# Modulation sums of the adaLN projection on the tensor engine, split into four groups and interleaved with the prologue's transposes

A Trainium2 kernel in raw Bass, reviewed for correctness before it was run.

## The reference

~~~python
import jax, jax.numpy as jnp
from jax import lax
import numpy as np
D_MODEL = 1024
BATCH = 1
SEQ = 1024
DEPTH = 1
DEC_BATCH = 8
DEC_SEQ = 1
PAST_LEN = 4096
PAGE_SIZE = 128
N_HEADS = 8
HEAD_DIM = 64
ATT_DIM = N_HEADS * HEAD_DIM
CONV_DIM = D_MODEL - ATT_DIM
CONV_GROUPS = 8
CONV_WIDTH = 3
Q_BLOCK = 128
EPS = 1e-6
SB_BIAS_INIT = -8.0
PROJ_WIDTHS = (CONV_DIM, CONV_DIM, CONV_DIM, CONV_DIM, ATT_DIM, ATT_DIM, ATT_DIM, ATT_DIM)
PROJ_DIM = 4 * CONV_DIM + 4 * ATT_DIM
kernel_name = "hymba_shortconv_stickbreaking_decode_step"
def _rmsnorm(x, g):
    xf = x.astype(jnp.float32)
    y = xf * lax.rsqrt(jnp.mean(xf * xf, axis=-1, keepdims=True) + EPS)
    return (y * g.astype(jnp.float32)).astype(x.dtype)
def _split_points():
    pts, acc = [], 0
    for w in PROJ_WIDTHS[:-1]:
        acc += w
        pts.append(acc)
    return pts
def _stick_breaking(q, k, v, b_sb, q_pos, k_pos):
    z = jnp.einsum('bqhd,bkhd->bhqk', q, k).astype(jnp.float32) * (HEAD_DIM ** -0.5)
    z = z + b_sb.astype(jnp.float32)[None, :, None, None]
    mask = k_pos[None, :] < q_pos[:, None]
    log_keep = jnp.where(mask, jax.nn.log_sigmoid(-z), 0.0)
    after = lax.cumsum(log_keep, axis=3, reverse=True) - log_keep
    a = jnp.where(mask, jnp.exp(jax.nn.log_sigmoid(z) + after), 0.0)
    return jnp.einsum('bhqk,bkhd->bqhd', a.astype(v.dtype), v)
def _prompt_attend(q, k, v, b_sb):
    B, S, H, Dh = q.shape
    nb = S // Q_BLOCK
    qb = q.reshape(B, nb, Q_BLOCK, H, Dh).transpose(1, 0, 2, 3, 4)
    k_pos = jnp.arange(S, dtype=jnp.int32)
    def block(args):
        q_blk, i = args
        q_pos = i * Q_BLOCK + jnp.arange(Q_BLOCK, dtype=jnp.int32)
        return _stick_breaking(q_blk, k, v, b_sb, q_pos, k_pos)
    o = lax.map(block, (qb, jnp.arange(nb, dtype=jnp.int32)))
    return o.transpose(1, 0, 2, 3, 4).reshape(B, S, H, Dh)
def _sample_attend(q, k, v, b_sb, pool_k, pool_v, page_table):
    Bd, L, H, Dh = q.shape
    past = page_table.shape[1] * pool_k.shape[1]
    past_k = pool_k[page_table].reshape(Bd, past, H, Dh)
    past_v = pool_v[page_table].reshape(Bd, past, H, Dh)
    kk = jnp.concatenate([past_k, k], axis=1)
    vv = jnp.concatenate([past_v, v], axis=1)
    q_pos = past + jnp.arange(L, dtype=jnp.int32)
    k_pos = jnp.arange(past + L, dtype=jnp.int32)
    return _stick_breaking(q, kk, vv, b_sb, q_pos, k_pos)
def _mixer_layer(x, c, conv_prev, attend, w_ada, b_ada, g_pre, w_in, conv_w,
                 g_conv, b_sb, g_attn, w_out, g_post):
    Bsz, L, _ = x.shape
    shift, scale, gate = jnp.split(jax.nn.silu(c) @ w_ada + b_ada, 3, axis=-1)
    h = _rmsnorm(x, g_pre) * (1 + scale[:, None]) + shift[:, None]
    p = h @ w_in
    hc, bc, cc, gc, q, k, v, ga = jnp.split(p, _split_points(), axis=-1)
    u = cc * hc
    u_pad = jnp.concatenate([conv_prev.astype(u.dtype), u], axis=1)
    conv_y = sum(conv_w[i] * u_pad[:, i:i + L] for i in range(CONV_WIDTH))
    new_conv = u_pad[:, L:]
    ya = _rmsnorm(bc * conv_y, g_conv) * jax.nn.silu(gc)
    q = q.reshape(Bsz, L, N_HEADS, HEAD_DIM)
    k = k.reshape(Bsz, L, N_HEADS, HEAD_DIM)
    v = v.reshape(Bsz, L, N_HEADS, HEAD_DIM)
    o = attend(q, k, v, b_sb).reshape(Bsz, L, ATT_DIM)
    yb = _rmsnorm(o, g_attn) * jax.nn.silu(ga)
    m = jnp.concatenate([ya, yb], axis=-1) @ w_out
    y = x + gate[:, None] * _rmsnorm(m, g_post)
    return y, k, v, new_conv
def setup_inputs(seed: int = 0) -> dict:
    key = jax.random.key(seed)
    ks = jax.random.split(key, 20)
    n_pages = PAST_LEN // PAGE_SIZE
    n_used = DEC_BATCH * n_pages
    n_pool = n_used + max(1, n_used // 4)
    f32 = jnp.float32
    D = D_MODEL
    page_table = jax.random.permutation(ks[0], n_pool)[:n_used].reshape(DEC_BATCH, n_pages).astype(jnp.int32)
    return {
        "x_prompt": jax.random.normal(ks[1], (BATCH, SEQ, D), f32),
        "x_sample": jax.random.normal(ks[2], (DEC_BATCH, DEC_SEQ, D), f32),
        "c_prompt": jax.random.normal(ks[3], (BATCH, D), f32),
        "c_sample": jax.random.normal(ks[4], (DEC_BATCH, D), f32),
        "cache_k": jax.random.normal(ks[5], (DEPTH, n_pool, PAGE_SIZE, N_HEADS, HEAD_DIM), f32),
        "cache_v": jax.random.normal(ks[6], (DEPTH, n_pool, PAGE_SIZE, N_HEADS, HEAD_DIM), f32),
        "state_conv": jax.random.normal(ks[7], (DEPTH, DEC_BATCH, CONV_WIDTH - 1, CONV_DIM), f32),
        "page_table": page_table,
        "w_ada": jax.random.normal(ks[8], (DEPTH, D, 3 * D), f32) * (0.5 * D ** -0.5),
        "b_ada": jax.random.normal(ks[9], (DEPTH, 3 * D), f32) * 0.02,
        "g_pre": 1.0 + 0.01 * jax.random.normal(ks[10], (DEPTH, D), f32),
        "w_in": jax.random.normal(ks[11], (DEPTH, D, PROJ_DIM), f32) * D ** -0.5,
        "conv_w": jax.random.normal(ks[12], (DEPTH, CONV_WIDTH, CONV_DIM), f32) * CONV_WIDTH ** -0.5,
        "g_conv": 1.0 + 0.01 * jax.random.normal(ks[13], (DEPTH, CONV_DIM), f32),
        "b_sb": SB_BIAS_INIT + 0.1 * jax.random.normal(ks[17], (DEPTH, N_HEADS), f32),
        "g_attn": 1.0 + 0.01 * jax.random.normal(ks[14], (DEPTH, ATT_DIM), f32),
        "w_out": jax.random.normal(ks[15], (DEPTH, CONV_DIM + ATT_DIM, D), f32) * (CONV_DIM + ATT_DIM) ** -0.5,
        "g_post": 1.0 + 0.01 * jax.random.normal(ks[16], (DEPTH, D), f32),
    }
def reference(x_prompt, x_sample, c_prompt, c_sample, cache_k, cache_v, state_conv,
              page_table, w_ada, b_ada, g_pre, w_in, conv_w, g_conv, b_sb, g_attn, w_out, g_post):
    xp, xs = x_prompt, x_sample
    kp_l, vp_l, cp_l, ks_l, vs_l, cs_l = [], [], [], [], [], []
    for l in range(DEPTH):
        weights = (w_ada[l], b_ada[l], g_pre[l], w_in[l], conv_w[l], g_conv[l],
                   b_sb[l], g_attn[l], w_out[l], g_post[l])
        conv0 = jnp.zeros((xp.shape[0], CONV_WIDTH - 1, CONV_DIM), xp.dtype)
        xp, kp, vp, cp = _mixer_layer(xp, c_prompt, conv0, _prompt_attend, *weights)
        pool_k, pool_v = cache_k[l], cache_v[l]
        attend_s = lambda q, k, v, b, pk=pool_k, pv=pool_v: _sample_attend(q, k, v, b, pk, pv, page_table)
        xs, ksn, vsn, csn = _mixer_layer(xs, c_sample, state_conv[l], attend_s, *weights)
        kp_l.append(kp); vp_l.append(vp); cp_l.append(cp)
        ks_l.append(ksn); vs_l.append(vsn); cs_l.append(csn)
    return (xp, xs, jnp.stack(kp_l), jnp.stack(vp_l), jnp.stack(cp_l),
            jnp.stack(ks_l), jnp.stack(vs_l), jnp.stack(cs_l))
_drawn_inputs = setup_inputs
def setup_inputs(seed=0):
    import zlib
    import numpy as np
    out = dict(_drawn_inputs(seed))
    spreads = {}
    factors = {'g_pre': 4.568, 'g_conv': 8.0, 'b_sb': 7.991, 'g_attn': 8.0, 'g_post': 8.0}
    for name, (base, spread) in spreads.items():
        noise = np.random.default_rng([zlib.crc32(name.encode()), seed]).standard_normal(out[name].shape)
        drawn = base * np.exp(spread * noise) if base else spread * noise
        out[name] = __import__('jax').numpy.asarray(drawn.astype(out[name].dtype))
    for name, factor in factors.items():
        out[name] = (out[name] * factor).astype(out[name].dtype)
    return out
~~~

## The kernel before

This version passed the check below.

Parts that the change does not touch are left out, as marked.

~~~python
from contextlib import ExitStack
import concourse.bass as bass
from concourse import mybir
F32 = mybir.dt.float32
BF16 = mybir.dt.bfloat16
F32R = mybir.dt.float32r
I32 = mybir.dt.int32
ALU = mybir.AluOpType
ACT = mybir.ActivationFunctionType
AX_X = mybir.AxisListType.X
P = 128
D = 1024
KT = D // P
SEQ = 1024
TT = SEQ // P
NB = 8
NT = SEQ + NB
NTP = SEQ + 32
CH = NT // 3
HALF = 512
GROUPS = HALF // P
HD = 64
NH = 8
QC = 512
PAGES = 32
NPAIR = PAGES // 2
NQUAD = PAGES // 4
EPS = 1e-6
CLAMP = 40.0
HIDE = -2.0 ** 100
ADA_AT = (8, 16)
OUT_UNITS = 2 * TT
WO_ORDER = [0, 4, 1, 5, 2, 6, 3, 7]
LAST_QUADS = (1, 3, 5, 7, 8, 9)
LAST_PV = 10
SAMPLE_AT = OUT_UNITS - 3
POOL_CONSTS = 9
SLOTS = 32
ACT_SET = "natural_log_exp_and_others"
Q_, K_, V_, GC_, GA_, HC_, CC_, BC_ = range(8)
PART = [4, 5, 6, 3, 7, 0, 2, 1]
PJ = 6
MS = 5
M_KN0, M_KN1, M_KNS, M_CUM0, M_CUM1 = range(MS)
PARTS = [(t, 0, t + 1) for t in range(4)]
for t in range(4, TT):
    PARTS += [(t, t - 3, 4), (t, 0, t - 3)]
UNITS = [(t, b0, nb, h) for t, b0, nb in PARTS for h in range(2)]
NU = len(UNITS)
CARRIED = [u for u, (t, b0, nb, h) in enumerate(UNITS) if t >= 4 and b0 == 0]
CARRIES = [u for u, (t, b0, nb, h) in enumerate(UNITS) if b0 > 0]
R_BA, R_GP, R_CW, R_GC, R_GA, NPAR = 0, 16, 24, 36, 40, 44
LINKS = 8
HB = NT // 2
SC = HB // 2
SLABS = ((0, 1), (0, 3), (1, 2))
PIECES = {"open": (((0, 1, range(0, 2)),), ((0, 1, range(2, 4)),), ((0, 5, range(0, 2)),), ((0, 5, range(2, 4)),)),
# ... lines 58 to 61 left out
EARLY = ((), (1, 5), (2, 6), (3, 7, 11), (4, 15), (12, 16), (13, 17))
GATING_AT = {0: 0, 1: 1, 2: 2, 4: 3, 5: 4, 6: 5}
def first_col(u):
    return QC - P * UNITS[u][2]
def pairs_at(slot):
    if slot < 6:
        return (2 * slot, 2 * slot + 1)
    late = [s for s in range(6, SLOTS) if s < 10 or s % 2 or s % 4 == 0]
    return (12 + late.index(slot),) if slot in late else ()
def pieces_at(u):
    i = u // 2
    step, chunk = ("open", "mid")[i] if i < 2 else i % 3, 2 + i // 3
    return [[(chunk + back, j, ks) for back, j, ks in piece] for piece in PIECES[step][2 * (u % 2):2 * (u % 2) + 2]]
def quad_of(slot):
    for parity, slots in ((1, (0, 3, 6, 8, 10, 12, 14, 16)), (0, (20, 22, 24, 26, 28, 30, 32, 33))):
        if slot in slots:
            return parity, slots.index(slot)
    return 0, None
def stick_breaking_mixer(nc, x_prompt, x_sample, c_prompt, c_sample, cache_k, cache_v, state_conv,
                         page_table, w_ada, b_ada, g_pre, w_in, conv_w, g_conv, b_sb, g_attn, w_out,
# ... lines 82 to 84 left out
    with ctx:
        ctx.enter_context(nc.allow_non_contiguous_dma(reason="per-channel rows of 512 bytes"))
        def sb(name, shape, dt=F32):
            return ctx.enter_context(nc.sbuf_tensor(name, shape, dt))
        def sem(name):
            return ctx.enter_context(nc.semaphore(name))
# ... lines 91 to 129 left out
        ident = sb("ident", [P, P])
        e32 = sb("e32", [P, 32])
        ntri = sb("ntri", [P, P], F32R)
        nones = sb("nones", [P, P], F32R)
# ... lines 134 to 149 left out
        def ada_at(n):
            return {0: (0, 1), 1: (1, 1), 2: (2, 1), 3: (1, 2), 4: (0, 2), 5: (1, 3), 7: (1, 4)}[n]
        xy = xT4[:, 0:TT * D].rearrange("p (t d) -> p t d", t=TT)
        yT = xy
# ... lines 154 to 161 left out
        q_rows = nc.dram_tensor("q_rows", (NB, HALF), F32, kind="Internal").ap()
        gp_row = nc.dram_tensor("gp_row", (1, D), F32, kind="Internal").ap()
        y_parts = nc.dram_tensor("y_parts", (2, GROUPS - 1, P, SEQ), F32, kind="Internal").ap()
        ps = ctx.enter_context(nc.psum_tensor("ps", [P, 8, HALF], F32))
        Z, OB, PJB, DB, MB = 0, 3, 4, 6, 7
        BX, BV, BY = PJB, PJB + 1, MB
        BANK = {1: BX, 2: BX, 5: BV, 3: BV, 6: BY, 7: BY, 4: BY}
# ... lines 169 to 179 left out
        x_scaled = sem("x_scaled"); xT_full = sem("xT_full")
        xT_act = sem("xT_act"); xT_dve = sem("xT_dve"); xT_sdve = sem("xT_sdve")
        ada_ps = sem("ada_ps"); ada_copied = sem("ada_copied")
        mod_ps = sem("mod_ps"); h_ready = sem("h_ready")
        qs_ps = sem("qs_ps"); qs_copied = sem("qs_copied")
        gate_ps = sem("gate_ps"); gate_step = sem("gate_step"); ssa_zero = sem("ssa_zero")
# ... lines 186 to 231 left out
        def wo(k):
            early = {WO_ORDER[0]: qT[:, :], WO_ORDER[1]: kT[:, 0:D],
# ... lines 234 to 236 left out
                     WO_ORDER[5]: rise[:, :, :].rearrange("p h c -> p (h c)")[:, 0:D]}
            return early.get(k, hT[:, k, 0:D])
        def ma(t):
            return (gcb if t % 2 else gab)[:, 0:D]
        def mm_(t):
            return (hcb if t % 2 else bcb)[:, 0:D]
        sA, sB = prod[0:NB, 0, :], prod[0:NB, 1, :]
        def yo(t):
            return (ub if t % 2 else oT)[:, 0:D]
        def tmp_s(b, k):
            return tmp[:, 192 + 32 * b + 8 * k:200 + 32 * b + 8 * k]
        def ada_cols(lo, n):
            return adaA[:, lo:lo + n] if lo < 2048 else adaB[:, lo - 2048:lo - 2048 + n]
        w_v = w_in.rearrange("a (k p) (s g c) -> s g p (a k) c", p=P, s=8, g=GROUPS)
        N_SMALL = 9
# ... lines 252 to 256 left out
        def _(sp_e):
            def bcast(ap, n):
                return ap.to_broadcast([P, n])
            ada_v = w_ada.rearrange("a (k p) (n c) -> n p (a k) c", p=P, c=HALF)
            x_v = x_prompt.rearrange("b (h t p) d -> h p (b t) d", p=P, h=2)
            ADA_FREE = {3: 2, 4: 1, 5: 4, 7: 5}
# ... lines 263 to 285 left out
            def pair_numbers(seq, r):
                _, numbers = nc.values_load_multi_w_load_instructions(
                    pages[0:1, bass.ds(seq * PAGES + (PAGES - 2 - r), 2)], engines=[mybir.EngineType.SP],
                    min_val=0, max_val=cache_k.shape[1] - 1)
                return numbers
            def load_pair(dst, cache, numbers, full):
                for j in range(2):
# ... lines 293 to 309 left out
            def body(g, first, last):
# ... lines 311 to 348 left out
                if not last:
                    for rr in range(2):
                        load_v(2 * g + 1, rr, 16 * g + 7)
            run_groups(sp_e, body, last_differs=True)
            def last_values(rrs):
                for rr in rrs:
# ... lines 355 to 413 left out
        def _(pool):
# ... lines 415 to 475 left out
            def body(g, first, last):
# ... lines 477 to 507 left out
                if not last:
                    weight_sum(g + 1, 0, 1)
            run_groups(pool, body, last_differs=True)
            pool.wait_ge(ss_var, 1)
            pool.tensor_tensor(rs[:, 0:16], ss[:, 0:16], half[:, 0:16], ALU.pow).then_inc(ss_rstd, 1)
# ... lines 513 to 523 left out
        def _(act):
# ... lines 525 to 558 left out
            def ada_copy(n):
                act.wait_ge(ada_ps, n + 1)
                run(ada_cols(HALF * n, HALF), ps[:, PJB + n % 2, :], ACT.Copy, ada_copied)
            for n in range(2):
                ada_copy(n)
# ... lines 564 to 573 left out
            def gate_strips(n):
                act.wait_ge(ada_ps, 5 + n)
                run(ada_cols(HALF * (4 + n), HALF), ps[:, DB, :], ACT.Copy, ada_copied)
            def load_w(g, part, slot):
                act.dma_start(wsl[:, slot, :, :], w_v[PART[part]][bass.ds(g, 1)].rearrange("a p k c -> (a p) k c"))\
# ... lines 579 to 701 left out
            def body(g, first, last):
# ... lines 703 to 765 left out
                decode_a(g, 1, first)
            run_groups(act, body, last_differs=True)
            squares(GROUPS - 1, 0)
            squares(GROUPS - 1, 1)
# ... lines 770 to 795 left out
        def _(v):
# ... lines 797 to 812 left out
            v.wait_ge(pool_const, POOL_CONSTS)
            v.tensor_reduce(e32[:, :], ident[:, :].rearrange("p (a i) -> p i a", a=4), AX_X, ALU.add)\
                .then_inc(dve_const, 1)
            v.tensor_copy(ntri[:, :], tri).then_inc(dve_const, 1)
# ... lines 817 to 822 left out
            v.wait_ge(cT_full, 1)
            v.tensor_copy(cT[:, :, 0:9], ps[:, MB, 0:9 * KT].rearrange("p (k c) -> p k c", k=KT)).then_inc(cT_copied, 1)
            v.wait_ge(par_full, 1)
            v.tensor_copy(par[:, :], ps[:, DB, 0:NPAR]).then_inc(par_copied, 1)
# ... lines 827 to 839 left out
            v.wait_ge(xT_full, 2 * KT + 1)
            v.tensor_copy(hT[:, :, SEQ:NT], ps[:, MB, 128:128 + NB * KT].rearrange("p (k b) -> p k b", k=KT))\
                .then_inc(xT_sdve, 1)
            v.wait_ge(mod_ps, 1)
            mps = ps[:, MB, 256:256 + 9 * 2 * KT].rearrange("p (k c) -> p k c", c=9)
            link(v.tensor_tensor(mods[:, :, :], mps, par[:, R_BA:R_BA + 16].unsqueeze(2).to_broadcast([P, 16, 9]), ALU.add))
            link(v.tensor_scalar(mods[:, KT:, :], mods[:, KT:, :], 1.0, None, ALU.add))
            link(v.tensor_tensor(mods[:, KT:, :], mods[:, KT:, :],
                                 par[:, R_GP:R_GP + 8].unsqueeze(2).to_broadcast([P, KT, 9]), ALU.mult))
            v.wait_ge(xT_act, KT)
            v.wait_ge(xT_sdve, 1)
            link(v.tensor_tensor(hT[:, :, SEQ:NT], hT[:, :, SEQ:NT], mods[:, KT:, 1:9], ALU.mult))
            v.tensor_tensor(hT[:, :, SEQ:NT], hT[:, :, SEQ:NT], mods[:, 0:KT, 1:9], ALU.add).then_inc(h_ready, 1)
# ... lines 853 to 858 left out
            PRO = links[0]
# ... lines 860 to 904 left out
            def body(g, first, last):
# ... lines 906 to 919 left out
                def own_heads(parity):
                    seq = 2 * g - parity
                    v.wait_ge(v_used, NQUAD * (seq + 1))
                    v.tensor_tensor(om[:, :].rearrange("p (h d) -> p h d", h=NH),
                                    ps[:, DB, :].rearrange("p (h d) -> p h d", h=NH),
                                    e32[:, 0:NH].unsqueeze(2).to_broadcast([P, NH, HD]), ALU.mult).then_inc(d_om, 1)
                def own_heads_copy(parity):
                    seq = 2 * g - parity
# ... lines 928 to 1016 left out
                v.tensor_scalar(zc[:, u % 3, lo:QC], ps[:, Z + u % 3, 0:QC - lo],
                                bsb[:, bass.ds(2 * g + h, 1)], CLAMP, ALU.add, ALU.min).then_inc(zc_ready, 1)
            def log_weights(g, u, first):
                h = UNITS[u][3]
                lo, par_ = first_col(u), u % 2
                back = lambda ap: ap[:, ::-1]
                v.wait_ge(rise_ready, NU * g + u + 1)
                v.wait_ge(ln_done, NU * g + u + 1)
                start, sums = 0.0, ps[:, Z + u % 3, 0:QC - lo]
                if u in CARRIED:
                    v.wait_ge(carry_ready, len(CARRIED) * g + CARRIED.index(u) + 1)
                    start = carry[:, h:h + 1]
                v.tensor_tensor_scan(back(sums), back(rise[:, par_, lo + 1:QC + 1]), back(sums),
                                     start, ALU.add, ALU.add).then_inc(scan_done, 1)
                v.wait_ge(scan_done, NU * g + u + 1)
                if u in CARRIES:
                    v.tensor_scalar(carry[:, h:h + 1], sums[:, 0:1], rise[:, par_, 0:1], None, ALU.add)\
                        .then_inc(carry_ready, 1)
                v.tensor_tensor(zc[:, u % 3, lo:QC], zc[:, u % 3, lo:QC], sums, ALU.subtract)\
                    .then_inc(lw_ready, 1)
            def out_copy(g):
                v.wait_ge(pv_done, NU * (g + 1))
                v.wait_ge(o_free, g + 1)
                v.tensor_copy(oT[:, QC:2 * QC], ps[:, OB, :]).then_inc(ob_ready, 1)
                v.wait_ge(ob_ready, g + 1)
            run_groups(v, body)
            for step in range(6):
                gating(GROUPS - 1, step, True)
            links[0] = 0
            base = PRO + GROUPS * LINKS
            def lk(ins):
                link(ins, base)
            v.wait_ge(ss_ps, 1)
            v.tensor_scalar(ss[:, 0:16], ps[:, MB, 0:16], 1.0 / HALF, EPS, ALU.mult, ALU.add).then_inc(ss_var, 1)
            def last_sequence():
                v.wait_ge(v_used, NQUAD * NB)
                v.tensor_tensor(om[:, :].rearrange("p (h d) -> p h d", h=NH), ps[:, DB, :].rearrange("p (h d) -> p h d", h=NH),
                                e32[:, 0:NH].unsqueeze(2).to_broadcast([P, NH, HD]), ALU.mult).then_inc(d_om, 1)
            def decode_rows():
                v.wait_ge(d_oT, NB)
                v.tensor_copy(osT[:, :, NB - 1:NB], ps[:, DB, 0:GROUPS].unsqueeze(2)).then_inc(d_free, 1)
                v.wait_ge(d_free, NB)
                blk = lambda k: tmp[:, 32 * k:32 * k + 32].rearrange("p (g b) -> p g b", g=GROUPS)
                chan = lambda row: par[:, row:row + GROUPS].unsqueeze(2).to_broadcast([P, GROUPS, NB])
                lk(v.tensor_tensor(blk(2), stT[:, :, :, 0], chan(R_CW), ALU.mult))
                lk(v.tensor_tensor(blk(4), stT[:, :, :, 1], chan(R_CW + 4), ALU.mult))
                lk(v.tensor_tensor(blk(2), blk(2), blk(4), ALU.add))
                lk(v.tensor_tensor(blk(4), samp[:, 0], chan(R_CW + 8), ALU.mult))
                lk(v.tensor_tensor(blk(2), blk(2), blk(4), ALU.add))
                lk(v.tensor_tensor(blk(2), blk(2), samp[:, 1], ALU.mult))
                v.tensor_copy(blk(3), osT[:, :, :]).then_inc(e_w, 1)
                v.wait_ge(e_w, 1)
                lk(v.tensor_tensor(blk(4), blk(2), chan(R_GC), ALU.mult))
                lk(v.tensor_tensor(blk(5), blk(3), chan(R_GA), ALU.mult))
                v.tensor_tensor(blk(6), blk(4), samp[:, 2], ALU.mult).then_inc(e_ysT, 1)
                v.tensor_tensor(blk(7), blk(5), samp[:, 3], ALU.mult).then_inc(e_ysT, 1)
                v.wait_ge(conv_ps, 1)
                lk(v.tensor_copy(om[0:NB, :], ps[0:NB, DB, :]))
                v.tensor_copy(qb[0:2, 0, :], ps[0:2, MB, :]).then_inc(conv_sb, 1)
            def decode_mean():
                v.wait_ge(ss_ps, 2)
                v.tensor_scalar(ss[0:NB, 16:18], ps[0:NB, MB, 16:18], 1.0 / HALF, EPS, ALU.mult, ALU.add)\
                    .then_inc(ss_var, 1)
            def sample_mix():
                v.wait_ge(ss_rstd, 2)
                v.wait_ge(s_rows, 4)
                lk(v.tensor_scalar(sA, sA, rs[0:NB, 16:17], None, ALU.mult))
                v.scalar_tensor_tensor(sA, sB, rs[0:NB, 17:18], sA, ALU.mult, ALU.add).then_inc(s_mix, 1)
            def sample_var():
                v.wait_ge(s_sq, 1)
                v.tensor_scalar(ss[0:NB, 22:23], ss[0:NB, 28:29], EPS, None, ALU.add).then_inc(s_var, 1)
            def sample_out():
                v.wait_ge(s_rstd, 1)
                lk(v.scalar_tensor_tensor(sA, sA, rs[0:NB, 22:23], gps, ALU.mult, ALU.mult))
                v.wait_ge(xr_full[TT % 4], 16 * (TT // 4 + 1))
                v.tensor_tensor(sA, sA, kring[0:NB, TT % 4].rearrange("p j c -> p (j c)"), ALU.add).then_inc(ys_ready, 1)
            v.wait_ge(ss_rstd, 1)
            for n in range(OUT_UNITS):
                t, j = divmod(n, 2)
                if n == LAST_PV:
                    last_sequence()
                if n == LAST_PV + 1:
                    decode_rows()
                if n == LAST_PV + 3:
                    decode_mean()
                if n == SAMPLE_AT + 1:
                    sample_mix()
                v.wait_ge(ma_ready, n + 1)
                if t >= 2 and j == 0:
                    v.wait_ge(msq, 2 * t - 2)
                half_cols = slice(HALF * j, HALF * (j + 1))
                v.scalar_tensor_tensor(mm_(t)[:, half_cols], ps[:, 2 * (n % 3) + 1, :], rs[:, 8 + t:9 + t],
                                       ma(t)[:, half_cols], ALU.mult, ALU.add).then_inc(m_ready, 1)
                if n == SAMPLE_AT + 1:
                    sample_var()
                    sample_out()
                if j == 0:
                    continue
                v.wait_ge(msq, 2 * t + 2)
                sq = 24 + 2 * (t % 2)
                v.scalar_tensor_tensor(ss[:, 20 + t % 2:21 + t % 2], ss[:, sq:sq + 1], EPS, ss[:, sq + 1:sq + 2],
                                       ALU.add, ALU.add).then_inc(m_var, 1)
                v.wait_ge(m_rstd, t + 1)
                if t >= 2:
                    v.wait_ge(y_out[t % 2], 16 * (t // 2))
                if t == 0:
                    v.wait_ge(gp_in, 16)
                residual = kring[:, t % 4].rearrange("p j c -> p (j c)")
                for cols in ([slice(0, D)] if t < TT - 1 else [slice(0, HALF), slice(HALF, D)]):
                    lk(v.scalar_tensor_tensor(yo(t)[:, cols], mm_(t)[:, cols], rs[:, 20 + t % 2:21 + t % 2],
                                              gp[:, cols], ALU.mult, ALU.mult))
                    v.wait_ge(xr_full[t % 4], 16 * (t // 4 + 1))
                    v.tensor_tensor(yo(t)[:, cols], yo(t)[:, cols], residual[:, cols], ALU.add).then_inc(y_ready, 1)
        @block.tensor
        def _(pe):
            def mm(out, l, r, start, stop):
                return nc.tensor.matmul(out, l, r, start=start, stop=stop, skip_group_check=True)
            pe.wait_ge(pool_const, POOL_CONSTS)
            pe.wait_ge(c_silu, 1)
            for k in range(KT):
                last = nc.tensor.transpose(ps[:, MB, 9 * k:9 * k + 9], cwk[:, P * k:P * (k + 1)], ident[0:9, 0:9])
            last.then_inc(cT_full, 1)
            pe.wait_ge(small_in, 16 * N_SMALL)
            nc.tensor.transpose(ps[:, DB, 0:NPAR], parN, ident[0:NPAR, 0:NPAR])
            for g in range(GROUPS):
                last = nc.tensor.transpose(ps[:, DB, 64 + 16 * g:80 + 16 * g], stN[:, g, :], ident[0:16, 0:16])
            last.then_inc(par_full, 1)
            pe.wait_ge(dve_const, 13)
            pe.wait_ge(cT_copied, 1)
            def strips(bank, lhs, n):
                slot, fill = ada_at(n)
                pe.wait_ge(ada_full[slot], 16 * fill)
                for k in range(KT):
                    j = k % 4
                    last = mm(ps[32 * j:32 * j + 32, bank, :], lhs(k), ada_slot[slot][:, k, :], k < 4, k >= 4)
                return last
            def ada(n):
                if n >= 2:
                    pe.wait_ge(ada_copied, n - 1)
                strips(PJB + n % 2, lambda k: cT[:, k, :], n).then_inc(ada_ps, 1)
            ada(0)
            ada(1)
            pe.wait_ge(x_scaled, TT + 1)
            for n in range(2 * KT):
                if n in ADA_AT:
                    ada(2 + ADA_AT.index(n))
                if n >= 4:
                    pe.wait_ge(xT_dve if n % 2 else xT_act, (n - 4) // 2 + 1)
                for j in range(4):
                    last = nc.tensor.transpose(ps[:, n % 4, P * j:P * (j + 1)],
                                               xy[:, 4 * (n % 2) + j, P * (n // 2):P * (n // 2 + 1)], ident[:, :])
                last.then_inc(xT_full, 1)
            ada(3)
            for k in range(KT):
                last = nc.tensor.transpose(ps[:, MB, P + NB * k:P + NB * (k + 1)], xs[:, P * k:P * (k + 1)],
                                           ident[0:NB, 0:NB])
            last.then_inc(xT_full, 1)
            pe.wait_ge(ada_copied, 4)
            pe.wait_ge(xT_sdve, 1)
            for k in range(2 * KT):
                last = mm(ps[:, MB, 256 + 9 * k:265 + 9 * k], ada_cols(P * k, P), e32[:, 0:9], True, True)
            last.then_inc(mod_ps, 1)
            pe.wait_ge(h_ready, 1)
            pe.wait_ge(par_copied, 2)
            strips(DB, lambda k: hT[:, k, SEQ:NTP], 4).then_inc(qs_ps, 1)
            pe.wait_ge(ada_copied, 4)
            def gate_strips(n):
                if n:
                    pe.wait_ge(gate_step, 3)
                else:
                    pe.wait_ge(qs_copied, 2)
                strips(DB, lambda k: cT[:, k, :], 5 + 2 * n).then_inc(ada_ps, 1)
            def gate_sums(n):
                pe.wait_ge(ada_copied, 5 + n)
                mm(ps[0:NB, DB, :], e32[:, 1:9], ada_cols(2048 + HALF * n, HALF), True, True).then_inc(gate_ps, 1)
                mm(ps[:, OB, :], e32[:, 0:1].to_broadcast([P, P]), ada_cols(2048 + HALF * n, HALF), True, True)\
                    .then_inc(gate_ps, 1)
            def body(g, first, last_):
                def project_qk(m):
                    part, chunk = divmod(m, 3)
                    if part == Q_:
                        pe.wait_ge(h_ready, 1 + KT * (chunk + 1))
                    if chunk == 0:
                        pe.wait_ge(w_full[part], 16)
                    if m >= 2:
                        pe.wait_ge(qk_free, m - 1)
                    for k in range(KT):
                        last = mm(ps[:, PJB + m % 2, 0:CH], wsl[:, part, k, :], hT[:, k, CH * chunk:CH * (chunk + 1)],
                                  k == 0, k == KT - 1)
                    last.then_inc(qk_full, 1)
                def project_b(c, ks=range(KT)):
                    if c == 0 and ks[0] == 0:
                        pe.wait_ge(w_full[3], 16 * (2 * g + 2))
                        pe.wait_ge(e_c11, 6 * g + 4)
                    if c == 1:
                        pe.wait_ge(d_c12, 6 * g + 4)
                    if c == 2:
                        pe.wait_ge(pj_free, PJ * g + 4)
                    for k in ks:
                        last = mm(ps[:, PJB + c % 2, 0:CH], wsl[:, 3, k, :], hT[:, k, CH * c:CH * (c + 1)],
                                  k == 0, k == KT - 1)
                    if ks[-1] == KT - 1:
                        last.then_inc(pj_full, 1)
                def product(i, j, ks=range(4)):
                    n, pair, s = 6 * g - 2 + i, i // 2, i % 2
                    sums = 4 * (3 * g - 1 + pair)
                    a, b = SLABS[pair]
                    if ks[0] == 0:
                        if j == 1:
                            if s == 0:
                                pe.wait_ge(w_full[a], 16 * (2 * g + (2 if pair else 1)))
                            if i == 0:
                                pe.wait_ge(pj_free, PJ * g + 1)
                            elif i == 2:
                                pe.wait_ge(pj_free, PJ * g + 3)
                            elif i == 3:
                                pe.wait_ge(ms_free, MS * g + M_CUM0 + 1)
                            else:
                                pe.wait_ge(e_c11, n)
                        if j == 5:
                            if i == 0:
                                pe.wait_ge(ms_free, MS * g)
                            elif i != 2:
                                pe.wait_ge(d_c12, n)
                            if first and i == 2:
                                pe.wait_ge(t_sum, 4)
                            if s == 0:
                                pe.wait_ge(s_sum, sums + 1)
                        if j == 2:
                            pe.wait_ge(st_seed, n + 1)
                        if j == 6 and s == 0:
                            pe.wait_ge(s_sum, sums + 2)
                        if j == 3:
                            pe.wait_ge(e_p5, n + 1)
                            if s == 0:
                                pe.wait_ge(s_sum, sums + 3)
                        if j == 7:
                            pe.wait_ge(e_u2, n + 1)
                            if s == 0:
                                pe.wait_ge(s_sum, sums + 4)
                        if j == 4:
                            pe.wait_ge(d_c22, n + 1)
                    c0, c1 = SC * s, HB + SC * s
                    for k in ks:
                        left = {1: wsl[:, a, k, :], 2: wsl[:, a, 4 + k, :], 3: S4[:, k, :], 4: wsl[:, b, 4 + k, :],
                                5: S1[:, k, :], 6: S2[:, k, :], 7: wsl[:, b, k, :]}[j]
                        right = {1: hT[:, k, c0:c0 + SC], 2: hT[:, 4 + k, c0:c0 + SC], 3: hT[:, 4 + k, c1:c1 + SC],
                                 4: T4[:, k, c0:c0 + SC], 5: T1[:, k, c0:c0 + SC], 6: T2[:, k, c0:c0 + SC],
                                 7: T3[:, k, c0:c0 + SC]}[j]
                        last = mm(ps[:, BANK[j], 0:SC], left, right, k == 0 and j in (1, 5), k == 3)
                    if ks[-1] == 3:
                        last.then_inc(st_full[j], 1)
                def values(c):
                    if c == 0:
                        pe.wait_ge(w_full[2], 16 * (2 * g + 1))
                        if first:
                            pe.wait_ge(qk_free, 5)
                        else:
                            pe.wait_ge(pj_free, PJ * g)
                    if c == 1:
                        pe.wait_ge(pj_free, PJ * g + 1)
                        if not first:
                            pe.wait_ge(e_c11, 6 * g)
                    if c == 2:
                        if first:
                            pe.wait_ge(qk_free, 6)
                        else:
                            pe.wait_ge(d_c12, 6 * g)
                    bank = BV if c == 2 else BX
                    if c < 2:
                        for j in range(4):
                            for k in range(KT):
                                t = 4 * c + j
                                last = mm(ps[:, bank, P * j:P * (j + 1)], hT[:, k, P * t:P * (t + 1)],
                                          wsl[:, 2, k, :], k == 0, k == KT - 1)
                    else:
                        for k in range(KT):
                            last = mm(ps[0:NB, bank, 0:P], hT[:, k, SEQ:NT], wsl[:, 2, k, :], k == 0, k == KT - 1)
                    last.then_inc(pj_full, 1)
                def misc_ready(n):
                    if not (first and n == 0):
                        pe.wait_ge(ms_free, MS * g + n)
                def query_rows():
                    pe.wait_ge(qs_copied, 1)
                    mm(ps[0:NB, DB, :], e32[:, 0:NB], qsP, True, True).then_inc(qs_ps, 1)
                def cumulate(k):
                    misc_ready(M_CUM1 if k else M_CUM0)
                    pe.wait_ge(d_sp, 2 * g + k + 1)
                    if k:
                        pe.wait_ge(pj_free, PJ * g + 5)
                    else:
                        pe.wait_ge(e_c11, 6 * g + 1)
                    bank = BV if k else BX
                    mm(ps[:, bank, 0:256], ntri[:, :].bitcast(F32), spd[:, :], True, True)
                    mm(ps[:, bank, 256:512], nones[:, :].bitcast(F32), spd[:, :], True, True).then_inc(ms_full, 1)
                def page_values(t):
                    parity, quad = quad_of(t)
                    if quad is None or (first and parity == 1):
                        return
                    value_quad(2 * g - parity, quad)
                def own_heads_T(parity):
                    pe.wait_ge(d_om, 2 * g - parity + 1)
                    heads_T(2 * g - parity)
                def scores(u):
# ... lines 1321 to 1329 left out
                    if diagonal:
                        for h in range(2):
                            mm(ps[:, Z + (u + h) % 3, P * (nb - 1):P * nb], unseen[:, :], ident_b[:, :], True, False)
                    for h in range(2):
                        rows_ = slice(HD * h, HD * (h + 1))
                        z = mm(ps[:, Z + (u + h) % 3, 0:P * nb], qT[rows_, P * t:P * (t + 1)],
                               kT[rows_, P * b0:P * (b0 + nb)], not diagonal, True)
                        z.then_inc(z_full, 1)
                def turn(u):
# ... lines 1339 to 1344 left out
                def outputs(u):
# ... lines 1346 to 1353 left out
                    for j in range(nb):
                        for h in range(2):
                            o = mm(ps[HD * h:HD * (h + 1), OB, cols], vN[:, b0 + j, HD * h:HD * (h + 1)],
                                   av[:, (u + h) % 3, P * j:P * (j + 1)],
                                   j == 0 and (t < 4 or b0 > 0), j == nb - 1 and b0 == 0)
# ... lines 1359 to 1375 left out
                for t in range(8):
# ... lines 1377 to 1391 left out
                    if first and t == 6:
                        mm(ps[:, BY, 0:SC], ident[:, :], hT[:, 0, 0:SC], True, True)
                    if t == 7:
                        key_rows(0)
# ... lines 1396 to 1431 left out
            def value_quad(seq, quad):
# ... lines 1433 to 1438 left out
                for j in range(4):
                    rr = 2 * quad + j // 2
                    last = mm(ps[32 * j:32 * j + NH, DB, :], apad[:, :, 4 * quad + j], vring[:, rr % 4, j % 2, :],
                              quad == 0, quad == NQUAD - 1)
                last.then_inc(v_used, 1)
            def v_fill(seq, rr):
                return 32 * (4 * seq + rr // 4 + 1)
            def heads_T(seq):
                for c in range(GROUPS):
                    last = mm(ps[:, DB, c:c + 1], om[:, P * c:P * (c + 1)], ones[:, 0:1], True, True)
                last.then_inc(d_oT, 1)
            run_groups(pe, body)
            def conv_rows():
# ... lines 1452 to 1455 left out
                for c in range(GROUPS):
                    last = nc.tensor.transpose(ps[0:2, MB, P * c:P * (c + 1)], tail[:, c, :], ident[:, :])
                last.then_inc(conv_ps, 1)
            def decode_sums():
                pe.wait_ge(conv_sb, 1)
                pe.wait_ge(e_exp, 1)
                for b in range(2):
                    for c in range(GROUPS):
                        last = mm(ps[0:NB, MB, 16 + b:17 + b], tmp[:, 32 * b + 8 * c:32 * b + 8 * c + 8], ones[:, 0:1],
                                  c == 0, c == GROUPS - 1)
                last.then_inc(ss_ps, 1)
            def out_unit(n, ks):
                t, j = divmod(n, 2)
                for k in ks:
                    for b in range(2):
                        if n == 0:
                            pe.wait_ge(wo_full[GROUPS * b + k], 16)
                            pe.wait_ge(part_in, 32 * (GROUPS - 1))
                        last = mm(ps[:, 2 * (n % 3) + b, :], yT[:, GROUPS * b + k, P * t:P * (t + 1)],
                                  wo(GROUPS * b + k)[:, HALF * j:HALF * (j + 1)], k == 0, k == GROUPS - 1)
                if k == GROUPS - 1:
                    last.then_inc(m_ps, 1)
            def sample_unit():
                pe.wait_ge(e_ysT, 2)
                for k in range(GROUPS):
                    for b in range(2):
                        for j in range(2):
                            strip = 32 * (2 * b + j)
                            last = mm(ps[strip:strip + NB, DB, :], tmp_s(b, k),
                                      wo(GROUPS * b + k)[:, HALF * j:HALF * (j + 1)], k == 0, k == GROUPS - 1)
                last.then_inc(s_ps, 1)
# ... lines 1487 to 1496 left out
            for b, src in enumerate((ssa, ssb)):
                for t in range(TT):
                    last = mm(ps[:, MB, 8 * b + t:8 * b + t + 1], src[:, P * t:P * (t + 1)], ones[:, 0:1], True, True)
            last.then_inc(ss_ps, 1)
            value_quad(NB - 1, 0)
# ... lines 1502 to 1517 left out
_INS = ["x_prompt", "x_sample", "c_prompt", "c_sample", "cache_k", "cache_v", "state_conv", "page_table",
        "w_ada", "b_ada", "g_pre", "w_in", "conv_w", "g_conv", "b_sb", "g_attn", "w_out", "g_post"]
_OUTS = [(1, SEQ, D), (NB, 1, D), (1, 1, SEQ, NH, HD), (1, 1, SEQ, NH, HD), (1, 1, 2, HALF),
         (1, NB, 1, NH, HD), (1, NB, 1, NH, HD), (1, NB, 2, HALF)]
def kernel(**inputs):
# ... lines 1523 to 1526 left out
    nc = _bacc.Bacc("TRN2", target_bir_lowering=False, num_devices=1, dynamic_dma_scratch_size=1024)
    nc.disable_value_cache = True
    arrays, args = {}, []
    for name in _INS:
        a = _np.ascontiguousarray(inputs[name])
        arrays[f"in_{name}_dram"] = a
        args.append(nc.dram_tensor(f"in_{name}_dram", a.shape, _mybir.dt.from_np(a.dtype), kind="ExternalInput").ap())
    for i, shape in enumerate(_OUTS):
        args.append(nc.dram_tensor(f"out_{i}_dram", shape, _mybir.dt.float32, kind="ExternalOutput").ap())
    stick_breaking_mixer(nc, *args)
    r = _run(nc, [arrays], core_ids=[0])
    return tuple(r.results[0][f"out_{i}_dram"] for i in range(len(_OUTS)))
~~~

## The change

The sixteen small matmuls that fold the strip sums of the adaLN projection into the shift and scale columns used to run as one block at the end of the prologue. They are now four groups of four, each issued once its 512-column piece of the projection has been copied to SBUF. The first three groups fill tensor-engine time between projection strips and x transposes, so only the last group remains before `mod_ps`. The vector engine should get its modulation earlier and `h_ready` should follow sooner.

~~~diff
--- before.py
+++ after.py
@@ -1153,10 +1153,16 @@
             def ada(n):
                 if n >= 2:
                     pe.wait_ge(ada_copied, n - 1)
                 strips(PJB + n % 2, lambda k: cT[:, k, :], n).then_inc(ada_ps, 1)
+            def mod_sums(n):
+                pe.wait_ge(ada_copied, n + 1)
+                for k in range(GROUPS * n, GROUPS * (n + 1)):
+                    last = mm(ps[:, MB, 256 + 9 * k:265 + 9 * k], ada_cols(P * k, P), e32[:, 0:9], True, True)
+                return last
             ada(0)
             ada(1)
+            mod_sums(0)
             pe.wait_ge(x_scaled, TT + 1)
             for n in range(2 * KT):
                 if n in ADA_AT:
                     ada(2 + ADA_AT.index(n))
@@ -1165,18 +1171,17 @@
                 for j in range(4):
                     last = nc.tensor.transpose(ps[:, n % 4, P * j:P * (j + 1)],
                                                xy[:, 4 * (n % 2) + j, P * (n // 2):P * (n // 2 + 1)], ident[:, :])
                 last.then_inc(xT_full, 1)
+                if n == 3:
+                    mod_sums(1)
             ada(3)
+            mod_sums(2)
             for k in range(KT):
                 last = nc.tensor.transpose(ps[:, MB, P + NB * k:P + NB * (k + 1)], xs[:, P * k:P * (k + 1)],
                                            ident[0:NB, 0:NB])
             last.then_inc(xT_full, 1)
-            pe.wait_ge(ada_copied, 4)
-            pe.wait_ge(xT_sdve, 1)
-            for k in range(2 * KT):
-                last = mm(ps[:, MB, 256 + 9 * k:265 + 9 * k], ada_cols(P * k, P), e32[:, 0:9], True, True)
-            last.then_inc(mod_ps, 1)
+            mod_sums(3).then_inc(mod_ps, 1)
             pe.wait_ge(h_ready, 1)
             pe.wait_ge(par_copied, 2)
             strips(DB, lambda k: hT[:, k, SEQ:NTP], 4).then_inc(qs_ps, 1)
             pe.wait_ge(ada_copied, 4)
~~~

## The check

The check is the build for the chip, then a run in the instruction-level simulator with its race detector on. The run must end, and the outputs must be finite and agree with the reference within bounds. The ways it can end:

A. it passes
B. a data race: two accesses to the same memory (SBUF, PSUM or DRAM) that nothing orders, a PSUM bank conflict among them
C. a semaphore race: a wait that different increments can meet, or an increment or clear that is not ordered with a wait and can change what the wait sees
D. deadlock or hang: instructions wait on each other for ever, whether the build finds the cycle, the simulator stops, or the run times out
E. NaN or inf turns up in an output or on the way
F. wrong values: finite, but they differ from the reference by more than the check allows
G. a read of memory that was never written or still holds another tile's data, or an access out of bounds
H. the build refuses the kernel: no space, an operand or instruction that the hardware rules do not allow, or a check of the builder such as low-precision accumulation
I. the chip stops the program with an error

## The review, before the run

**Bank MB, last group (highest risk).** MB is one 2 KiB PSUM bank per partition, and three column ranges of it matter here.
- Columns 0:72 hold the transposed c.
- Columns 128:192 hold the transposed sample rows.
- Columns 256:400 hold the modulation sums.

The new tensor-engine order at the end is `ada(3)`, `mod_sums(2)`, eight sample transposes into `ps[:, MB, P + NB * k:...]` with `xT_full` reaching 17, then `mod_sums(3).then_inc(mod_ps, 1)`.

The vector engine waits for that same 17 in `v.wait_ge(xT_full, 2 * KT + 1)`. It then reads `ps[:, MB, 128:128 + NB * KT]` and signals `xT_sdve`.

The old code held the matmuls behind `pe.wait_ge(xT_sdve, 1)`, and the change deletes that line. The only wait left inside `mod_sums(3)` is `pe.wait_ge(ada_copied, 4)`. That increment should come from ScalarE's copy of strip 3, which needs `ada_ps` at 4. PE raises `ada_ps` in `ada(3)`, before the sample transposes, so it says nothing about the vector read.

The last four matmuls (k = 12..15, columns 364:400) and the vector copy are therefore both released after the transposes, with nothing ordering them. The bytes are disjoint, but bank and partitions are the same. The Trainium skill's PSUM page says a TensorE write and a VectorE read on one bank and quadrant collide even at disjoint columns, and that guarding must be by bank. The deleted wait had no other visible purpose: neither `ada_cols` nor `e32` depends on the sample copy.

The later `v.wait_ge(mod_ps, 1)` orders PE's write before the second vector read. It does nothing for the first read.

A rescue would need ScalarE's copy of strip 3 to wait for the vector's sample copy. The omitted ScalarE lines could contain that, but nothing shown suggests it.

**Bank MB, earlier groups.** `mod_sums(0)` follows `pe.wait_ge(cT_copied, 1)`, so the vector read of columns 0:72 has finished. `mod_sums(1)` at n == 3 and `mod_sums(2)` after `ada(3)` precede the sample transposes in PE order, and no MB reader is active then. Safe.

**Written bits.** Each sum is a single matmul with start and stop both true. The sample transposes may clear bits over the bank, but they leave the data of columns 256:364 in place. No matmul accumulates there before the vector engine has read the sums. Safe.

**Counts on `ada_copied`.** Group n waits for n + 1 and reads columns 512n to 512n + 511, which copy n writes. All four groups lie below 2048, so they stay in `adaA`. The waits are 1, 2, 3 and 4; the later `ada_copied` waits are unchanged. Safe.

**Index coverage.** GROUPS is 4, so groups 0..3 cover k = 0..15 exactly once. Columns 256 + 9k run to 399, inside the 512-column bank. The vector's `mps` view covers the same 144 columns.

**Deadlock.** ScalarE visibly runs `ada_copy(0)` and `ada_copy(1)` together, before the part that must serve the x transposes. Of PE's own signals, PE's waits for 1 and 2 therefore need only `ada_ps`, which is already raised. `ada(2)` is issued at n == 8, so copy 2 can finish without the sample transposes. Copy 3 was needed before `mod_ps` in the old order too.

**Operands.** `e32` is covered by `dve_const` 13. Strip banks PJB and PJB + 1 keep the same waits. `mod_ps` is still incremented once, after all sixteen matmuls, because PE completes in order.

**Numerics.** Each matmul has the same operands and destination as before. A race aside, the values are unchanged.

**Least trusted place.** `mod_sums(3).then_inc(mod_ps, 1)` directly after the sample transposes, without the wait on `xT_sdve`.

Chances: A 0.13, B 0.80, C 0.01, D 0.02, E 0.01, F 0.01, G 0.01, H 0.005, I 0.005.

Forecast: B.

## The result

The version failed with a data race.

~~~text
PsumBankConflict: PSUM bank conflict (core 0): DVE READ(ps) and the earlier PE WRITE(ps) both use PSUM bank 7, partitions 0-31, and nothing orders them: the earlier instruction is PE instruction #133 and engine DVE is only synchronized with PE instructions through #129. Two engines may not access one 2048-byte PSUM bank within the same 32-partition quadrant at the same time, reads included and whether or not their bytes overlap (here partitions 0-127 on PE and 0-127 on DVE): the bank is one single-ported RAM per partition and the hardware does not arbitrate. On trn2 the NEFF runs to completion and NRT reports TRAINIUM_NC_ERROR_TYPE_PSUM_COLLISION (NRT_EXEC_COMPLETED_WITH_ERR, code 1004), a colliding read can return corrupted data and a colliding Activation or DVE write is mostly dropped; measured for every pairing of a PE write, an Activation read or write and a DVE read or write in one block, clean across quadrants and across banks. Order the two with a semaphore wait, or put them on different banks. (neuron-cc's scheduler fences such pairs, in a pass concourse does not run; Tile serializes the accesses to each PSUM bank.)
Prior Instruction I-12109 :  PE Matmult out=[dt.float32@ps_set+3975:[[4096, 128], [1, 9]]] in=[dt.float32@e32_set:[[32, 128], [1, 9]], dt.float32@prod_set+1920:[[2048, 128], [1, 128]]] start_tensor_calc=True stop_tensor_calc=True tile_size=(128, 128) tile_position=(0, 0)  update:S[mod_ps]++1
Current Instruction I-10293 : DVE TensorCopy wait:S[xT_full]>=17 out=[dt.float32@hT_set+1024:[[8448, 128], [1056, 8], [1, 8]]] in=[dt.float32@ps_set+3712:[[4096, 128], [1, 64]]]  update:S[xT_sdve]++1
~~~

## The repair

A later version passed the same check. Against the failing version:

~~~diff
--- before.py
+++ after.py
@@ -1174,18 +1174,19 @@
                 last.then_inc(xT_full, 1)
                 if n == 3:
                     mod_sums(1)
             ada(3)
             mod_sums(2)
             for k in range(KT):
                 last = nc.tensor.transpose(ps[:, MB, P + NB * k:P + NB * (k + 1)], xs[:, P * k:P * (k + 1)],
                                            ident[0:NB, 0:NB])
             last.then_inc(xT_full, 1)
+            pe.wait_ge(xT_sdve, 1)
             mod_sums(3).then_inc(mod_ps, 1)
             pe.wait_ge(h_ready, 1)
             pe.wait_ge(par_copied, 2)
             strips(DB, lambda k: hT[:, k, SEQ:NTP], 4).then_inc(qs_ps, 1)
             pe.wait_ge(ada_copied, 4)
             def gate_strips(n):
                 if n:
                     pe.wait_ge(gate_step, 3)
                 else:
~~~

## Why

The fault is in the last lines of the new tensor-engine order. After eight sample transposes into `ps[:, MB, P + NB * k:P + NB * (k + 1)]`, PE raises `xT_full` and goes straight to `mod_sums(3).then_inc(mod_ps, 1)`. The change deleted `pe.wait_ge(xT_sdve, 1)`, which had stood between the two.

That `xT_full` increment is the seventeenth: sixteen from the x transposes and one from the samples. The vector engine waits for exactly that, `v.wait_ge(xT_full, 2 * KT + 1)`. It then copies `ps[:, MB, 128:128 + NB * KT]` into `hT[:, :, SEQ:NT]` and raises `xT_sdve`. From the seventeenth increment on, neither the vector read nor the last four matmuls wait for the other, so they can run in either order or at once.

The addresses in the message match this.
- Bank 7 starts at element 7 * 512 = 3584.
- The copy reads from 3712, which is column 128 of MB.
- The matmul writes at 3975, which is column 391 = 256 + 9 * 15. It is therefore k = 15, the last matmul of the last group and the one that raises `mod_ps`.

The bytes are disjoint, but both operands span partitions 0-127 of the same bank.

The message says DVE is synchronised with PE only through #129, while the matmul is #133. The gap of four fits the four matmuls of `mod_sums(3)` following the transpose that raised `xT_full`. The numbering itself is not printed, so this is a match and not a proof.

The other wait in the group, `pe.wait_ge(ada_copied, n + 1)` with n = 3, does not help. Strip 3's `ada_ps` increment comes from `ada(3)`, before the sample transposes. The report lists the k = 15 matmul as the prior instruction and the copy as the current one, with nothing ordering them. ScalarE's copy of strip 3 therefore did not depend on the vector's copy. The vector's later `v.wait_ge(mod_ps, 1)` comes after the copy in that engine's order, so it protects only the second read.

The repair adds one line, `pe.wait_ge(xT_sdve, 1)`, between the sample transposes and `mod_sums(3)`. `xT_sdve` is raised by the copy itself, so it fires when the read is complete, and PE cannot write MB again before that. This is a true ordering of the two accesses, so it cures the fault and does not merely silence the check. It adds no cycle: the copy waits for `xT_full` at 17, which PE raises before the wait, and the version before the change had the same wait after the same transposes and passed. The repaired version passed.

The rest of the split is unrelated to the fault. The repair leaves `mod_sums(0)`, `mod_sums(1)` and `mod_sums(2)` in their early places, and the passing run accepts them. They come before the sample transposes in PE order, so the `xT_full` wait orders them ahead of the copy.

Moving `mod_sums(3)` in front of the sample transposes would also put all sixteen sums before the increment that the vector's copy waits for. That is not run. The evidence does not say how far the two accesses would overlap in time on hardware, nor whether the repaired split is faster than the original block.

## On a chip

It can, when the two accesses overlap in time. The Trainium skill's page "PSUM — Partial Sum Buffer" reports that a TensorE write and a VectorE read on one bank and quadrant raise `PSUM_COLLISION` (status 1004) even at disjoint columns, and that colliding reads mostly get wrong data; here that would be the sample columns of `hT`. No chip run of this kernel is shown.

## The review in hindsight

The review was right in letter and in place. The deciding step was to ask what the deleted `pe.wait_ge(xT_sdve, 1)` had protected. It is not an operand dependency, since "neither `ada_cols` nor `e32` depends on the sample copy". It is the vector engine's read of the same bank, released by the same `xT_full` value that PE had just raised.

The review also checked that the remaining wait on `ada_copied` and the later `mod_ps` wait could not stand in for it. It left one rescue open in ScalarE lines that are not printed; the report closed that one, because the matmul and the copy were found unordered. Its finding that the three earlier groups are safe was borne out when the repair left them where they were and passed. The tool's operands, columns 391 and 128 of bank 7, are the pair the review named.

## What to carry to other kernels

When a change splits or moves a block of matmuls and drops a wait, find out what the wait ordered besides the operands, and look for a reader or writer of the output's PSUM bank on another engine. Disjoint columns do not separate two engines in PSUM; the unit is the bank and the 32-partition quadrant. A piece that stays before the matmul or transpose that raises the reader's semaphore is ordered ahead of that one read by engine order, and the bank's other users still have to be checked. A piece that lands after it in the same bank and quadrant has to be ordered behind the reader's completion, or the reader has to wait for that piece too.
